# Transformer trunk: latent, gated linear and cross attention with convolutional feed-forward

A Trainium2 kernel in raw Bass, and a series of changes to it. Each change is traced through the code, then its result is given.

A setup block builds the masks, the rotary sine and cosine tables and the lower bounds, and then `nc.Fori(0, DEPTH)` runs one layer per trip with the residual `h` kept in SBUF. The tensor engine multiplies operands split into high and low parts and accumulates in the eight PSUM banks `pb`. The scalar engine evaluates the activations and copies high parts out of PSUM, while the vector engine computes low parts, normalisations, softmax scaling, the recurrent level sweep and the residual adds. Named semaphores order the engines against each other and guard the reuse of banks. Inside one engine, `link` increments a chain semaphore on an instruction and waits for that count before the engine goes on.

## The inputs

The reference program's inputs, by name, type and shape:

~~~text
x: float32 [1, 512, 1024]
mem: float32 [1, 256, 1024]
positions: int32 [1, 512]
norm_mix: float32 [2, 1024]
w_in: float32 [2, 1024, 2384]
mla_q_lat_norm: float32 [2, 256]
w_q_up: float32 [2, 256, 768]
mla_kv_lat_norm: float32 [2, 256]
w_kv_up: float32 [2, 256, 1024]
mla_q_norm: float32 [2, 192]
mla_k_norm: float32 [2, 192]
gla_w_gate: float32 [2, 16, 128]
gla_b_gate: float32 [2, 128]
gla_out_norm: float32 [2, 64]
hgrn_lb_logits: float32 [2, 256]
hgrn_out_norm: float32 [2, 64]
w_mix_out: float32 [2, 1024, 1024]
norm_ca: float32 [2, 1024]
norm_mem: float32 [2, 1024]
w_ca_q: float32 [2, 1024, 512]
w_ca_kv: float32 [2, 1024, 1024]
ca_q_norm: float32 [2, 128]
ca_k_norm: float32 [2, 128]
w_ca_out: float32 [2, 512, 1024]
norm_ffn: float32 [2, 1024]
w_ffn_in: float32 [2, 1024, 5632]
ffn_conv_w: float32 [2, 3, 2816]
ffn_conv_b: float32 [2, 2816]
w_ffn_out: float32 [2, 2816, 1024]
~~~

## The kernel

This version passes the check below. Parts that the changes do not touch are left out, as marked.

~~~python
def build_trunk(nc, A, out):
    import concourse.bass as bass
    from concourse import mybir
    from contextlib import ExitStack
    from types import SimpleNamespace
    import math
    import numpy as np
    f32, f32r, bf16 = mybir.dt.float32, mybir.dt.float32r, mybir.dt.bfloat16
    i32, u8 = mybir.dt.int32, mybir.dt.uint8
    ACT, ALU, AX = mybir.ActivationFunctionType, mybir.AluOpType, mybir.AxisListType
    P = 128
    DEPTH, D, P_IN = A.w_in.shape
    SEQ = A.x.shape[1]
    NM = A.mem.shape[1]
    NT, KD, MT = SEQ // P, D // P, NM // P
    QL, KVL = A.w_q_up.shape[1], A.w_kv_up.shape[1]
    NH = 4
    NOPE = VD = P
    QK = A.w_q_up.shape[2] // NH
    ROPE = QK - NOPE
    GDK, GDV = A.gla_w_gate.shape[2] // NH, A.gla_out_norm.shape[1]
    RANK = A.gla_w_gate.shape[1]
    HDK, HDV = A.hgrn_lb_logits.shape[1] // NH, A.hgrn_out_norm.shape[1]
    DFF = A.w_ffn_out.shape[1]
    CONV = A.ffn_conv_w.shape[1]
    FC = DFF // P
    FG = 2
    FCG = FC // FG
    EPS, MASKED, TAU, THETA, LB_FLOOR, BLOCK = 1e-6, -1e30, 16.0, 10000.0, 1e-30, 64
    C_QL, C_KVL = 0, QL
    C_ROPE = C_KVL + KVL
    C_BQ = C_ROPE + ROPE
    C_BK = C_BQ + NH * GDK
    C_BV = C_BK + NH * GDK
    C_LR = C_BV + NH * GDV
    C_BR = C_LR + RANK
    C_CQ = C_BR + NH * GDV
    C_CF = C_CQ + NH * HDK
    C_CI = C_CF + NH * HDK
    C_CG = C_CI + NH * HDV
    HALF = D // 2
    VG = NH * GDV + RANK
# ... lines 43 to 48 left out
    ROWS = at
# ... lines 50 to 54 left out
    SPREAD = at
    slabs, slab_at = [], {}
    def slab(name, nk, cols, src):
        slab_at[name] = len(slabs)
        slabs.append((nk, cols, src))
    def cut(w, k0, nk, c0, cols):
        def parts(l, dst):
            yield (dst[:, 0:nk * cols].rearrange("p (k c) -> p k c", k=nk),
                   w[l, k0 * P:(k0 + nk) * P, c0:c0 + cols].rearrange("(k p) c -> p k c", p=P))
        return parts
# ... lines 65 to 67 left out
    PAIR = 2 * QK
    def q_up_parts(n):
        def parts(l, dst):
            for k in range(2):
                src = A.w_q_up[l, k * P:(k + 1) * P, n * PAIR:(n + 1) * PAIR].rearrange("p (h x) -> p h x", h=2)
                for x0, x1 in ((0, NOPE), (NOPE, QK)):
                    d = dst[:, k * PAIR + 2 * x0:k * PAIR + 2 * x1].rearrange("p (h x) -> p h x", h=2)
                    yield d, src[:, :, x0:x1]
        return parts
    def kv_up_parts(n):
        def parts(l, dst):
            for k in range(2):
                src = A.w_kv_up[l, k * P:(k + 1) * P].rearrange("p (h x) -> p h x", h=NH)
                yield (dst[:, k * NH * P:(k + 1) * NH * P].rearrange("p (h x) -> p h x", h=NH),
                       src[:, :, n * P:(n + 1) * P])
        return parts
# ... lines 84 to 87 left out
    FEATS = [C_CF, C_CF + P, C_CQ, C_CQ + P, C_BQ, C_BK]
    for n, c in enumerate(FEATS):
        slab(("feat", n), KD, P, cut(A.w_in, 0, KD, c, P))
    TOKS = {"vg": (C_BV, VG, (3, 3, 2)), "br": (C_BR, NH * GDV, (4, 4)),
# ... lines 92 to 95 left out
    def halves(name, w, nk_all, k0=0, out_cols=HALF):
        for half in range(2):
            for n in range((nk_all + 1) // 2):
                nk = min(2, nk_all - 2 * n)
                slab((name, half, n), nk, out_cols, cut(w, k0 + 2 * n, nk, half * out_cols, out_cols))
# ... lines 101 to 110 left out
    NS = len(slabs)
    RAW, SPLIT, SLAB = 3, 3, 1024
    with ExitStack() as ctx:
        def sb(name, shape, dt=f32):
            return ctx.enter_context(nc.sbuf_tensor(name, shape, dt))
# ... lines 116 to 133 left out
        KB = 1024
        ARENA = 141 * KB + 256
        arena = sb("arena", [P, ARENA // 4])
        base = nc.sbuf_base - ARENA
        def place(name, kb, shape, dt=f32):
            size = 4 * int(np.prod(shape[1:]))
            assert int(kb * KB) + size <= ARENA, name
            return nc.alloc_sbuf_tensor_at(name, shape, dt, offset=base + int(kb * KB))
# ... lines 142 to 160 left out
        k_hat = place("k_hat", R3 + 8, [P, 3, NT, P])
        state = place("state", R3 + 14, [P, NT - 1, 512])
        o_sq = place("o_sq", R3 + 20, [P, 512])
        Q, K = place("Q", R4, [P, 3, SEQ]), place("K", R4 + 6, [P, 3, SEQ])
        decay = place("decay", R4 + 12, [P, 3, SEQ])
        decay_m = place("decay_m", R4 + 18, [P, 3, SEQ // 2])
        vg_tok = place("vg_tok", R5, [P, NT, VG])
# ... lines 168 to 192 left out
        pos_f = place("pos_f", 3, [P, NT])
        ang = place("ang", 4, [P, NT, ROPE // 2])
        turns_i = place("turns_i", 5, [P, NT, ROPE // 2], i32)
        turns = place("turns", 6, [P, NT, ROPE // 2])
        over = place("over", 7, [P, NT, ROPE // 2])
        freq = place("freq", 8, [P, ROPE // 2])
        idx_i, idx_j = place("idx_i", 9, [P, P], i32), place("idx_j", 10, [P, P], i32)
        mk = [place(f"mk{i}", 11 + i, [P, P], i32) for i in range(3)]
        pb = [ctx.enter_context(nc.psum_tensor(f"bank{i}", [P, 512], f32)) for i in range(8)]
        names = """lo_split hi_split slab_used vectors_in spread_in mem_in rows_t gains_ready chain_v chain_a
            hT_mm x_hi_done x_lo_done ss_done r_done r_diag_done r_mm r_bc_done
            lat_mm lat_evac lat_sq_done lat_hi_done lat_lo_done lat_ss_mm r_lat_done
            rope_mm rope_evac q_mm q_evac k_mm k_evac v_mm v_evac qk_ss qk_r qk_done qkT_mm qkT_evac
            feat_mm feat_evac f_sig q_silu tok_mm tok_evac lr_t lr_evac gate_mm gate_exp gate_min gate_done
            score_mm score_max score_exp probs_done probsT_mm probsT_evac pv_mm pv_hi pv_lo
            sweep_mm swept_v swept_a level_done khat_t khat_evac u_mm state_done o_mm o_evac o_ss o_r o_done yT_mm yT_hi yT_lo
            proj_mm h_added mem_ss mem_r memT_mm m_hi_done m_lo_done ckv_mm ckv_evac ck_ss ck_r ck_done ckT_mm ckT_evac
            cq_mm cq_evac cq_ss cq_r cq_done cqT_mm cqT_evac
            ffn_mm gate_ready silu_done act_ready a_hi_done a_lo_done set_up lbT""".split()
        S = SimpleNamespace(**{n: ctx.enter_context(nc.semaphore(n)) for n in names})
        raw_in = [ctx.enter_context(nc.semaphore(f"raw_in{i}")) for i in range(RAW)]
        every_sem = [vars(S)[n] for n in names] + raw_in
        x_in = ctx.enter_context(nc.semaphore("x_in"))
        stored = ctx.enter_context(nc.semaphore("stored"))
        def gain(name, n):
            c = rows_of[name][0] + n
            return gains[:, c:c + 1]
        def spread_col(name):
            c, n = spread_of[name]
            return spread[:, c:c + n]
        def nope_of(tok, t):
            return tok[:, t, :].rearrange("p (r y) -> p r y", r=2)[:, :, 0:2 * NOPE].rearrange("p r (h x) -> p r h x", h=2)
        def rope_of(tok, t):
            return tok[:, t, :].rearrange("p (r y) -> p r y", r=2)[:, :, 2 * NOPE:PAIR].rearrange("p r (h x) -> p r h x", h=2)
        def chain(eng, sem):
            count = [0]
            def link(ins):
                count[0] += 1
                ins.then_inc(sem, 1)
                eng.wait_ge(sem, count[0])
            return link
        with nc.Block() as block:
            @block.sync
            def _(sp):
                for t in range(NT):
                    sp.dma_start(h[:, t, :], A.x[0, t * P:(t + 1) * P, :]).then_inc(x_in, 16)
                sp.dma_start(pos_i[:, :], A.positions[0].rearrange("(t p) -> p t", p=P),
                             allow_slow_non_contiguous=True).then_inc(S.mem_in, 16)
                sp.dma_start(lb_rows[:, :], A.hgrn_lb_logits.rearrange("l (c p) -> (l c) p", p=P)
                             ).then_inc(S.vectors_in, 16)
# ... lines 243 to 252 left out
            def _(pe):
                pe.wait_ge(S.set_up, 1)
                pe.wait_ge(S.vectors_in, 16)
                pe.transpose(pb[0][:, 0:2 * DEPTH], lb_rows[:, :], ident[0:2 * DEPTH, 0:2 * DEPTH]
                             ).then_inc(S.lbT, 1)
            @block.scalar
            def _(eng):
                eng.wait_ge(S.gate_min, 1)
                eng.activation(lb_t[:, 2], lb_t[:, 1], ACT.Exp).then_inc(S.gate_exp, 1)
                eng.wait_ge(S.gate_done, 1)
                eng.activation(sin[:, :, :], ang[:, :, :], ACT.Sin).then_inc(S.r_done, 1)
                eng.wait_ge(S.gate_done, 2)
                eng.activation(cos[:, :, :], turns[:, :, :], ACT.Sin).then_inc(S.r_done, 1)
            @block.vector
            def _(dve):
                link = chain(dve, S.chain_a)
                dve.memset(ones[:, :], 1.0)
                dve.memset(eps_c[:, :], EPS)
                inv = (np.float32(THETA) ** (-np.arange(0, ROPE, 2, dtype=np.float32) / np.float32(ROPE))).astype(np.float32)
                for j in range(ROPE // 2 - 1):
                    dve.memset(freq[:, j:j + 1], float(inv[j]))
                link(dve.memset(freq[:, ROPE // 2 - 1:ROPE // 2], float(inv[-1])))
                dve.wait_ge(S.feat_mm, 2)
                for m, mask in pair_mask.items():
                    s = m.bit_length() - 1
                    dve.tensor_scalar(mk[0][:, :], idx_i[:, :], s, None, ALU.logical_shift_right)
                    link(dve.tensor_scalar(mk[1][:, :], idx_j[:, :], s, None, ALU.logical_shift_right))
                    link(dve.tensor_tensor(mk[2][:, :], mk[0][:, :], mk[1][:, :], ALU.subtract))
                    link(dve.tensor_scalar(mk[1][:, :], mk[2][:, :], 1.0, None, ALU.is_equal))
                    link(dve.tensor_scalar(mk[2][:, :], idx_i[:, :], s, 1, ALU.logical_shift_right, ALU.bitwise_and))
                    link(dve.tensor_tensor(mask[:, :], mk[1][:, :], mk[2][:, :], ALU.mult))
                dve.wait_ge(S.lbT, 1)
                link(dve.tensor_copy(lb_t[:, 0], pb[0][:, 0:2 * DEPTH].rearrange("p (l c) -> p c l", c=2)))
                link(dve.reduce_max(lb_t[:, 3, :, 0:1], lb_t[:, 0], AX.X))
                dve.tensor_tensor(lb_t[:, 1], lb_t[:, 0], lb_t[:, 3, :, 0:1].to_broadcast([P, 2, DEPTH]),
                                  ALU.subtract).then_inc(S.gate_min, 1)
                dve.wait_ge(S.gate_exp, 1)
                link(dve.reduce_sum(lb_t[:, 4, :, 0:1], lb_t[:, 2], AX.X))
                link(dve.reciprocal(lb_t[:, 5, :, 0:1], lb_t[:, 4, :, 0:1]))
                link(dve.tensor_tensor(lb_t[:, 6], lb_t[:, 2], lb_t[:, 5, :, 0:1].to_broadcast([P, 2, DEPTH]), ALU.mult))
                link(dve.tensor_copy(lb_t[:, 7, :, 0:1], lb_t[:, 6, :, 0:1]))
                for l in range(1, DEPTH):
                    link(dve.tensor_tensor(lb_t[:, 7, :, l:l + 1], lb_t[:, 7, :, l - 1:l], lb_t[:, 6, :, l:l + 1], ALU.add))
                link(dve.tensor_tensor(lb_all[:, :, :], lb_t[:, 7], lb_t[:, 6, :, 0:1].to_broadcast([P, 2, DEPTH]),
                                       ALU.subtract))
                dve.wait_ge(S.mem_in, 16)
                link(dve.tensor_copy(pos_f[:, :], pos_i[:, :]))
                link(dve.tensor_tensor(ang[:, :, :], pos_f[:, :].unsqueeze(2).to_broadcast([P, NT, ROPE // 2]),
                                       freq[:, :].unsqueeze(1).to_broadcast([P, NT, ROPE // 2]), ALU.mult))
                link(dve.tensor_scalar(turns_i[:, :, :], ang[:, :, :], 1 / (2 * math.pi), None, ALU.mult))
                link(dve.tensor_copy(turns[:, :, :], turns_i[:, :, :]))
                c1 = 6.28125
                c2 = float(np.float32(math.floor((2 * math.pi - c1) * 2 ** 20) / 2 ** 20))
                c3 = 2 * math.pi - c1 - c2
                for c in (c1, c2, c3):
                    link(dve.scalar_tensor_tensor(ang[:, :, :], turns[:, :, :], -c, ang[:, :, :], ALU.mult, ALU.add))
                def wrap(a):
                    for cmp, lim, turn in ((ALU.is_gt, math.pi, -2 * math.pi), (ALU.is_lt, -math.pi, 2 * math.pi)):
                        link(dve.tensor_scalar(over[:, :, :], a, lim, turn, cmp, ALU.mult))
                        link(dve.tensor_tensor(a, a, over[:, :, :], ALU.add))
                wrap(ang[:, :, :])
                link(dve.tensor_scalar(turns[:, :, :], ang[:, :, :], math.pi / 2, None, ALU.add))
                wrap(turns[:, :, :])
                bound = float(np.nextafter(np.float32(math.pi), np.float32(0)))
                dve.tensor_scalar(ang[:, :, :], ang[:, :, :], bound, -bound, ALU.min, ALU.max).then_inc(S.gate_done, 1)
                dve.tensor_scalar(turns[:, :, :], turns[:, :, :], bound, -bound, ALU.min, ALU.max).then_inc(S.gate_done, 1)
                dve.wait_ge(S.r_done, 2)
        def clear_semaphores():
            nc.all_engine_barrier()
            nums = sorted(s.num for s in every_sem)
            assert nums == list(range(nums[0], nums[0] + len(nums)))
            nc.gpsimd.sem_clear(range(nums[0], nums[-1] + 1))
            nc.all_engine_barrier()
        clear_semaphores()
        H_ADDS = 2 * NT
        ATT, R_MIX, R_CA, R_FFN, R_LAT, R_MEM = 0, 128, 140, 152, 164, 180
        R_CK, R_CQ = 186, 210
        R_QK, R_O = 260, 420
        LEVELS = (0, 1, 2, 4, 8, 16, 32, 64)
        def block_decay(m, rows_, f):
            buf = decay if m.bit_length() % 2 else decay_m
            return buf[rows_, f, 0:SEQ // m]
        layers = ctx.enter_context(ExitStack())
        layer = layers.enter_context(nc.Fori(0, DEPTH))
        with nc.Block() as block:
# ... lines 338 to 372 left out
            def _(pe):
                freed, count = {}, {}
                def mark(ins, sem):
                    ins.then_inc(sem, 1)
                    count[id(sem)] = count.get(id(sem), 0) + 1
                    return sem, count[id(sem)]
                def claim(b):
                    if b in freed:
                        pe.wait_ge(*freed[b])
                def use(name):
                    i = slab_at[name]
                    nk, cols, _ = slabs[i]
                    pe.wait_ge(S.lo_split, i + 1)
                    return [w[i % SPLIT][:, 0:nk * cols].rearrange("p (k c) -> p k c", k=nk) for w in (w_hi, w_lo)]
                def product(o, a, b, first, last):
                    (ah, al), (bh, bl) = a, b
                    pe.matmul(o, ah, bh, start=first, stop=False)
                    pe.matmul(o, ah, bl, start=False, stop=False)
                    return pe.matmul(o, al, bh, start=False, stop=last)
                def transpose_h(w):
                    if w:
# ... lines 394 to 401 left out
                def spread_r(n):
                    claim(4)
                    pe.wait_ge(S.r_diag_done, n + 1)
                    mark(pe.matmul(pb[4][:, :], ones[:, :], r_diag[:, :, :].rearrange("p t c -> p (t c)"),
                                   start=True, stop=True), S.r_mm)
                    freed[4] = (S.r_bc_done, n + 1)
                def feature_chunk(name, b, w, done, evac):
# ... lines 409 to 416 left out
                def token_group(names, b0, cols, x, k0, ready, done, evac, nt=NT):
# ... lines 418 to 420 left out
                    for n in names:
                        wh, wl = use(n)
                        for kk in range(slabs[slab_at[n]][0]):
                            if ready is not None:
                                pe.wait_ge(*ready(k))
                            for t in range(nt):
# ... lines 427 to 437 left out
                def attend(base, score, width, pv_rhs, values, pT):
                    items = NH * NT
                    for i in range(items + 3):
                        if i < items:
                            hd, t = divmod(i, NT)
                            claim(4 + i % 2)
                            mark(score(pb[4 + i % 2], hd, t), S.score_mm)
                            freed[4 + i % 2] = (S.score_exp, base + i + 1)
                        j = i - 2
                        if 0 <= j < items:
                            hd, t = divmod(j, NT)
                            b = 6 + j % 2
                            claim(b)
                            pe.wait_ge(S.probs_done, base + j + 1)
                            src = (probs if base == 0 else cprobs)[j % 2]
                            for n in range(width(t)):
                                mm = pe.transpose(pb[b][:, n * P:(n + 1) * P], src[:, n * P:(n + 1) * P], ident[:, :])
                            mark(mm, S.probsT_mm)
                            freed[b] = (S.probsT_evac, base + j + 1)
                        j = i - 3
                        if 0 <= j < items and j % NT == NT - 1:
                            hd = j // NT
                            claim(hd)
                            pe.wait_ge(S.probsT_evac, base + j + 1)
                            n_blocks = width(NT - 1)
                            for n in range(n_blocks):
                                q0 = pv_rhs(n)
                                mm = pe.matmul(pb[hd][:, q0:SEQ], values(n, hd), pT[:, n, q0:SEQ],
                                               start=(n == 0), stop=(n == n_blocks - 1))
                            mark(mm, S.pv_mm)
                            freed[hd] = (S.pv_lo, base // NT + hd + 1)
# ... lines 469 to 475 left out
                X = (x_hi, x_lo)
# ... lines 477 to 486 left out
                L = (lat_hi, lat_lo)
# ... lines 488 to 534 left out
                for li, m in enumerate(LEVELS):
                    for hh in range(2 * NH):
                        f, rows_ = (0, slice(GDK * hh, GDK * (hh + 1))) if hh < NH else \
                            (1 + (hh - NH) // 2, slice(HDK * (hh % 2), HDK * (hh % 2 + 1)))
                        claim(hh)
                        pe.wait_ge(S.level_done, 2 * li + (1 if hh < NH else 2))
                        for n in range(NT):
                            j0, j1, i0 = (n * P, (n + 1) * P, n * P) if m < 64 else (n * P, n * P + 64, n * P + 64)
# ... lines 543 to 545 left out
                        freed[hh] = (S.swept_v, 2 * NH * li + hh + 1) if m < 16 else \
                            (S.swept_a, 2 * NH * (li - 5) + hh + 1)
                pe.wait_ge(S.level_done, 2 * len(LEVELS) + 2)
                for f in range(3):
                    claim(f)
# ... lines 551 to 588 left out
                def project(name, nk, ready, x, base):
                    for half in range(2):
                        token_group([(name, half, n) for n in range((nk + 1) // 2)], 4 * half, HALF, x, 0, ready,
                                    S.proj_mm, (S.h_added, base + NT * half))
# ... lines 593 to 627 left out
                def ca_score(bank, hd, t):
                    return pe.matmul(bank[:, 0:NM], cqT[:, hd, t * P:(t + 1) * P], ckT[:, hd, :], start=True, stop=True)
# ... lines 630 to 641 left out
            def _(act_):
# ... lines 643 to 653 left out
                def ahead(name):
                    split_through(slab_at[name] + SPLIT - 1)
                def inverse_rms(dst, tmp, ss, n, done):
                    link(act_.activation(tmp, ss, ACT.Ln, bias=eps_c[:, 0:1], scale=1.0 / n))
                    act_.activation(dst, tmp, ACT.Exp, scale=-0.5).then_inc(done, 1)
                def norm(w, name, r_col):
                    for k in range(KD):
                        act_.wait_ge(S.hT_mm, w * KD + k + 1)
                        act_.activation(x_hi[:, k, :], pb[4 + k % 4][:, :], ACT.Copy, scale=gain(name, k)).then_inc(S.x_hi_done, 1)
                        if k % 2 == 1:
                            t = k // 2
                            link(act_.activation(junk[:, :], h[:, t, :], ACT.Square, accum_out=small[:, r_col + t:r_col + t + 1]))
                    inverse_rms(small[:, r_col + 8:r_col + 12], small[:, r_col + 4:r_col + 8], small[:, r_col:r_col + 4], D, S.r_done)
                def attend(base, n_keys, scale, pT, pr):
                    items = NH * NT
                    for i in range(items + 3):
                        if i < items:
                            hd, t = divmod(i, NT)
                            n = n_keys(t)
                            c = ATT + base + i
                            act_.wait_ge(S.score_max, base + i + 1)
                            if i >= 2:
                                act_.wait_ge(S.probsT_mm, base + i - 1)
                            act_.activation(pr[i % 2][:, 0:n], pb[4 + i % 2][:, 0:n], ACT.Exp, bias=small[:, c + 32:c + 33],
                                            scale=scale, accum_out=small[:, c + 64:c + 65]).then_inc(S.score_exp, 1)
                        j = i - 2
                        if 0 <= j < items:
                            hd, t = divmod(j, NT)
                            nb = n_keys(t) // P
                            act_.wait_ge(S.probsT_mm, base + j + 1)
                            if t == 0 and hd:
                                act_.wait_ge(S.pv_mm, base // NT + hd)
                            act_.activation(pT[:, 0:nb, t * P:(t + 1) * P],
                                            pb[6 + j % 2][:, 0:nb * P].rearrange("p (n q) -> p n q", n=nb),
                                            ACT.Copy).then_inc(S.probsT_evac, 1)
                        j = i - 3
                        if 0 <= j < items and j % NT == NT - 1:
                            hd = j // NT
                            act_.wait_ge(S.pv_mm, base // NT + hd + 1)
                            act_.activation(x_hi[:, hd, :], pb[hd][:, :], ACT.Copy).then_inc(S.pv_hi, 1)
# ... lines 694 to 746 left out
                link(act_.activation(K[:, 1:3, :], decay[:, 1:3, :], ACT.Sigmoid, scale=-1.0))
                act_.activation(decay[:, 1:3, :], decay[:, 1:3, :], ACT.Sigmoid).then_inc(S.f_sig, 1)
                ahead(("vg", 2))
                act_.wait_ge(S.feat_evac, 4)
                act_.activation(Q[:, 1:3, :], Q[:, 1:3, :], ACT.Silu).then_inc(S.q_silu, 1)
                def r_mix(t):
                    return small[:, R_MIX + 8 + t:R_MIX + 9 + t]
# ... lines 754 to 762 left out
                for t in range(NT):
                    act_.wait_ge(S.tok_mm, 2 * NT + t + 1)
                    act_.activation(ci_tok[:, t, :], pb[t][:, 0:256], ACT.Copy, scale=r_mix(t))
                    act_.activation(sg_tok[:, t, 256:512], pb[t][:, 256:512], ACT.Silu, scale=r_mix(t)).then_inc(S.tok_evac, 1)
                act_.wait_ge(S.gate_mm, 1)
                link(act_.activation(gate_tmp[:, :], pb[5][:, :], ACT.Abs, bias=gain("gla_b_gate", 0)))
                link(act_.activation(gate_tmp[:, :], gate_tmp[:, :], ACT.Exp, scale=-1.0))
                act_.activation(gate_tmp[:, :], gate_tmp[:, :], ACT.Ln, bias=ones[:, 0:1]).then_inc(S.gate_exp, 1)
                act_.wait_ge(S.gate_min, 1)
                act_.activation(decay[:, 0, :], decay[:, 0, :], ACT.Exp, scale=1.0 / TAU).then_inc(S.gate_done, 1)
                attend(0, lambda t: (t + 1) * P, QK ** -0.5, probsT, probs)
                act_.wait_ge(S.swept_v, 5 * 2 * NH)
# ... lines 775 to 802 left out
                for k in range(KD):
                    act_.wait_ge(S.memT_mm, k // 2 + 1)
                    act_.activation(m_hi[:, k, :], pb[4 + k // 2][:, (k % 2) * NM:(k % 2 + 1) * NM], ACT.Copy,
                                    scale=gain("norm_mem", k)).then_inc(S.m_hi_done, 1)
                act_.wait_ge(S.mem_r, 1)
                for half in range(2):
# ... lines 809 to 849 left out
            def _(dve):
                link = chain(dve, S.chain_v)
                def scaled(ap, n, col, like):
                    return small[:, col:col + n].unsqueeze(2).to_broadcast(like)
                def norm(w, name, r_col, n_spread):
                    for k in range(KD):
                        dve.wait_ge(S.x_hi_done, w * KD + k + 1)
                        dve.scalar_tensor_tensor(x_lo[:, k, :], pb[4 + k % 4][:, :], gain(name, k), x_hi[:, k, :].bitcast(f32),
                                                 ALU.mult, ALU.subtract).then_inc(S.x_lo_done, 1)
                    if n_spread is None:
                        return
                    dve.wait_ge(S.r_done, w + 1)
                    dve.tensor_tensor(r_diag[:, :, :], ident[:, :].unsqueeze(1).to_broadcast([P, NT, P]),
                                      small[:, r_col + 8:r_col + 12].unsqueeze(2).to_broadcast([P, NT, P]),
                                      ALU.mult).then_inc(S.r_diag_done, 1)
                    dve.wait_ge(S.r_mm, n_spread + 1)
                    dve.tensor_copy(r_bc[:, :], pb[4][:, :]).then_inc(S.r_bc_done, 1)
                    dve.wait_ge(S.r_bc_done, n_spread + 1)
                def attend(base, n_keys, scale, causal, pr):
                    items = NH * NT
                    for i in range(items + 3):
                        if i < items:
                            hd, t = divmod(i, NT)
                            n = n_keys(t)
                            bank = pb[4 + i % 2]
                            c = ATT + base + i
                            dve.wait_ge(S.score_mm, base + i + 1)
                            if causal:
                                link(dve.memset(bank[0:BLOCK, n - BLOCK:n], MASKED))
                            link(dve.reduce_max(small[:, c:c + 1], bank[:, 0:n], AX.X))
                            dve.tensor_scalar(small[:, c + 32:c + 33], small[:, c:c + 1], -scale, None, ALU.mult
                                              ).then_inc(S.score_max, 1)
                        j = i - 1
                        if 0 <= j < items:
                            n = n_keys(j % NT)
                            c = ATT + base + j
                            dve.wait_ge(S.score_exp, base + j + 1)
                            link(dve.reciprocal(small[:, c + 96:c + 97], small[:, c + 64:c + 65]))
                            dve.tensor_scalar(pr[j % 2][:, 0:n], pr[j % 2][:, 0:n], small[:, c + 96:c + 97], None, ALU.mult
                                              ).then_inc(S.probs_done, 1)
                        j = i - 3
                        if 0 <= j < items and j % NT == NT - 1:
                            hd = j // NT
                            dve.wait_ge(S.pv_hi, base // NT + hd + 1)
                            dve.tensor_tensor(x_lo[:, hd, :], pb[hd][:, :], x_hi[:, hd, :].bitcast(f32), ALU.subtract
                                              ).then_inc(S.pv_lo, 1)
                def add_to_h(base):
                    for half in range(2):
                        for t in range(NT):
                            dve.wait_ge(S.proj_mm, base + half * NT + t + 1)
                            c = slice(half * HALF, (half + 1) * HALF)
                            dve.tensor_tensor(h[:, t, c], h[:, t, c], pb[4 * half + t][:, :], ALU.add).then_inc(S.h_added, 1)
                link(dve.tensor_scalar(lb_floor[:, :], lb_all[:, :, bass.ds(layer, 1)].squeeze(2), 1.0, None, ALU.mult))
                dve.tensor_scalar(lb_rest[:, :], lb_floor[:, :], -1.0, 1.0, ALU.mult, ALU.add)
                link(dve.memset(small[:, 519:520], 0.0))
                link(dve.tensor_scalar(lb_floor[:, :], lb_floor[:, :], LB_FLOOR, None, ALU.max))
                dve.wait_ge(S.gains_ready, 1)
                norm(0, "norm_mix", R_MIX, 0)
                def lat_lo_part(n):
                    g_ = gain("mla_q_lat_norm", n) if n < 2 else gain("mla_kv_lat_norm", n - 2)
                    dve.wait_ge(S.lat_hi_done, n + 1)
                    dve.scalar_tensor_tensor(lat_lo[:, n, :], lat[:, n, :], g_, lat_hi[:, n, :].bitcast(f32),
                                             ALU.mult, ALU.subtract).then_inc(S.lat_lo_done, 1)
# ... lines 913 to 919 left out
                def prepare(z, t):
# ... lines 921 to 929 left out
                    for hd in range(NH):
                        for part, x, n in ((nope, 0, NOPE), (rope, NOPE, ROPE)):
                            head = part[:, hd // 2, hd % 2, :]
                            col = c + hd + (32 if x else 0)
                            last = dve.tensor_tensor_reduce(out=junk_v[:, hd, x:x + n], in0=head, in1=head, scale=1.0, scalar=0.0,
                                                            op0=ALU.mult, op1=ALU.add, accum_out=small[:, col:col + 1])
                    link(last)
                    dve.tensor_tensor(small[:, c + 64:c + 68], small[:, c:c + 4], small[:, c + 32:c + 36], ALU.add
                                      ).then_inc(S.qk_ss, 1)
                    dve.wait_ge(S.qk_r, z * NT + t + 1)
# ... lines 940 to 953 left out
                    dve.tensor_tensor(x1, rot[:, 0], rot[:, 1], ALU.subtract)
                    dve.tensor_tensor(x2, rot[:, 2], rot[:, 3], ALU.add).then_inc(S.qk_done, 1)
                    dve.wait_ge(S.qk_done, z * NT + t + 1)
                dests = [decay[:, 1, :], decay[:, 2, :], Q[:, 1, :], Q[:, 2, :], Q[:, 0, :], K[:, 0, :]]
                def feature(n):
                    dve.wait_ge(S.feat_mm, n + 1)
                    dve.scalar_tensor_tensor(dests[n], pb[n % 4][:, :], GDK ** -0.5 if n == 4 else 1.0, r_bc[:, :],
                                             ALU.mult, ALU.mult).then_inc(S.feat_evac, 1)
# ... lines 962 to 971 left out
                prepare(1, 1)
                feature(5)
                prepare(1, 2)
                prepare(1, 3)
                dve.wait_ge(S.f_sig, 1)
                for n in range(2):
                    r, fl = lb_rest[:, n:n + 1], lb_floor[:, n:n + 1]
                    dve.tensor_scalar(K[:, 1 + n, :], K[:, 1 + n, :], r, None, ALU.mult)
                    link(dve.tensor_scalar(decay[:, 1 + n, :], decay[:, 1 + n, :], r, fl, ALU.mult, ALU.add))
                    dve.tensor_scalar(decay[:, 1 + n, :], decay[:, 1 + n, :], 1.0, None, ALU.min)
                dve.wait_ge(S.feat_evac, 6)
                dve.wait_ge(S.q_silu, 1)
                link(dve.tensor_scalar(Q[:, 1:3, :], Q[:, 1:3, :], HDK ** -0.5, None, ALU.mult))
                dve.wait_ge(S.lr_t, 1)
                dve.tensor_copy(lrT[:, :], pb[4][0:RANK, :]).then_inc(S.lr_evac, 1)
                dve.wait_ge(S.gate_exp, 1)
                link(dve.tensor_scalar(decay[:, 0, :], pb[5][:, :], gain("gla_b_gate", 0), 0.0, ALU.add, ALU.min))
                dve.tensor_tensor(decay[:, 0, :], decay[:, 0, :], gate_tmp[:, :], ALU.subtract).then_inc(S.gate_min, 1)
                attend(0, lambda t: (t + 1) * P, QK ** -0.5, True, probs)
                dve.wait_ge(S.gate_done, 1)
                dve.wait_ge(S.qkT_mm, 4 * NT)
                dve.memset(state[:, 0, :], 0.0).then_inc(S.level_done, 1)
                dve.memset(state[:, 1:, :], 0.0).then_inc(S.level_done, 1)
                def next_level(li, f0, f1):
                    m = LEVELS[li]
                    if m == 0:
                        return dve.tensor_tensor(Q[:, f0:f1, :], Q[:, f0:f1, :], decay[:, f0:f1, :], ALU.mult)
                    nb = SEQ // (2 * m)
                    for f in range(f0, f1):
                        d = block_decay(m, slice(0, P), f).rearrange("p (b two) -> p b two", two=2)
                        q = Q[:, f, :].rearrange("p (b two m) -> p b two m", two=2, m=m)
                        k = K[:, f, :].rearrange("p (b two m) -> p b two m", two=2, m=m)
                        dve.tensor_tensor(q[:, :, 1, :], q[:, :, 1, :], d[:, :, 0:1].to_broadcast([P, nb, m]), ALU.mult)
                        dve.tensor_tensor(k[:, :, 0, :], k[:, :, 0, :], d[:, :, 1:2].to_broadcast([P, nb, m]), ALU.mult)
                        last = dve.tensor_tensor(block_decay(2 * m, slice(0, P), f), d[:, :, 0], d[:, :, 1], ALU.mult)
                    return last
                for li, m in enumerate(LEVELS):
                    for x in range(2):
                        dve.wait_ge(S.sweep_mm, 2 * NH * li + NH * (x + 1))
                        next_level(li, *((0, 1) if x == 0 else (1, 3))).then_inc(S.level_done, 1)
                        dve.wait_ge(S.level_done, 2 * li + x + 3)
                        if m >= 16:
                            continue
# ... lines 1015 to 1022 left out
                for n in range(NT - 1):
                    dve.wait_ge(S.u_mm, n + 1)
                    for hh in range(2 * NH):
# ... lines 1026 to 1028 left out
                        if n == 0:
                            st = dve.tensor_copy(state[r, n, c], u)
                        else:
                            st = dve.scalar_tensor_tensor(state[r, n, c], state[r, n - 1, c], block_decay(P, r, f)[:, n:n + 1],
                                                          u, ALU.mult, ALU.add)
                    st.then_inc(S.state_done, 1)
                    dve.wait_ge(S.state_done, n + 1)
# ... lines 1036 to 1041 left out
                    dve.reduce_sum(small[:, c:c + 8], sq, AX.X).then_inc(S.o_ss, 1)
                    dve.wait_ge(S.o_r, n + 1)
                    link(dve.tensor_tensor(o, o, scaled(small, 8, c + 64, [P, 8, 64]), ALU.mult))
                    g0 = spread_of["gla_out_norm"][0]
                    link(dve.tensor_tensor(o_tok[:, n, :].rearrange("p (m h x) -> p m h x", m=2, x=64),
                                           o_tok[:, n, :].rearrange("p (m h x) -> p m h x", m=2, x=64),
                                           spread[:, g0:g0 + 128].rearrange("p (m x) -> p m x", m=2).unsqueeze(2)
                                           .to_broadcast([P, 2, NH, 64]), ALU.mult))
                    dve.tensor_tensor(o_tok[:, n, :], o_tok[:, n, :], sg_tok[:, n, :], ALU.mult).then_inc(S.o_done, 1)
                for c in range(4):
                    dve.wait_ge(S.yT_hi, c + 1)
                    dve.tensor_tensor(y_lo[:, NH + c, :], pb[2 + c][:, :], y_hi[:, NH + c, :].bitcast(f32), ALU.subtract
                                      ).then_inc(S.yT_lo, 1)
                add_to_h(0)
                for k in range(KD):
                    dve.wait_ge(S.m_hi_done, k // 2 * 2 + 2)
                    dve.scalar_tensor_tensor(m_lo[:, k, :], pb[4 + k // 2][:, (k % 2) * NM:(k % 2 + 1) * NM], gain("norm_mem", k),
                                             m_hi[:, k, :].bitcast(f32), ALU.mult, ALU.subtract).then_inc(S.m_lo_done, 1)
                norm(1, "norm_ca", R_CA, None)
                dve.wait_ge(S.ckv_evac, 2 * MT)
                keys = ckv_tok[:, :, :].rearrange("p m (h x) -> p m h x", h=NH)[:, :, :, 0:P]
                link(dve.tensor_tensor(ckv_sq[:, :, :, :], keys, keys, ALU.mult))
                dve.reduce_sum(small[:, R_CK:R_CK + 8], ckv_sq[:, :, :, :].rearrange("p m h x -> p (m h) x"), AX.X).then_inc(S.ck_ss, 1)
                dve.wait_ge(S.ck_r, 1)
                link(dve.tensor_tensor(keys, keys, small[:, R_CK + 16:R_CK + 24].rearrange("p (m h) -> p m h", m=MT).unsqueeze(3)
                                       .to_broadcast([P, MT, NH, P]), ALU.mult))
                dve.tensor_tensor(keys, keys, spread_col("ca_k_norm").unsqueeze(1).unsqueeze(1).to_broadcast([P, MT, NH, P]),
                                  ALU.mult).then_inc(S.ck_done, 1)
                for t in range(NT):
                    c = R_CQ + 4 * t
                    q = cq_tok[:, t, :].rearrange("p (h x) -> p h x", h=NH)
# ... lines 1073 to 1076 left out
                for t in range(NT):
                    c = R_CQ + 4 * t
                    q = cq_tok[:, t, :].rearrange("p (h x) -> p h x", h=NH)
                    dve.wait_ge(S.cq_r, t + 1)
                    link(dve.tensor_tensor(q, q, scaled(small, NH, c + 32, [P, NH, P]), ALU.mult))
                    dve.tensor_tensor(q, q, spread_col("ca_q_norm").unsqueeze(1).to_broadcast([P, NH, P]), ALU.mult
                                      ).then_inc(S.cq_done, 1)
                attend(NH * NT, lambda t: NM, P ** -0.5, False, cprobs)
                add_to_h(H_ADDS)
                for i in range(2):
                    dve.memset(gate_in[i][:, 0:CONV - 1], 0.0)
                norm(2, "norm_ffn", R_FFN, 1)
                for g in range(FG):
                    for c in range(FCG):
                        n = g * FCG + c
                        gi, cv = gate_in[n % 2], conv[n % 2]
                        def w_(t):
                            return gain("ffn_conv_w", t * FC + n)
                        dve.wait_ge(S.ffn_mm, 2 * n + 1)
                        dve.tensor_tensor(gi[:, CONV - 1:], pb[2 * (n % 2)][:, :], r_bc[:, :], ALU.mult).then_inc(S.gate_ready, 1)
                        dve.wait_ge(S.gate_ready, n + 1)
                        link(dve.tensor_scalar(cv[:, :], gi[:, 0:SEQ], w_(0), gain("ffn_conv_b", n), ALU.mult, ALU.add))
                        for t in range(1, CONV - 1):
                            link(dve.scalar_tensor_tensor(cv[:, :], gi[:, t:t + SEQ], w_(t), cv[:, :], ALU.mult, ALU.add))
                        dve.scalar_tensor_tensor(cv[:, :], gi[:, CONV - 1:], w_(CONV - 1), cv[:, :], ALU.mult, ALU.add
                                                 ).then_inc(S.silu_done, 1)
                        dve.wait_ge(S.ffn_mm, 2 * n + 2)
                        link(dve.tensor_tensor(up_s[n % 2][:, :], pb[2 * (n % 2) + 1][:, :], r_bc[:, :], ALU.mult))
                        dve.wait_ge(S.silu_done, 2 * n + 2)
                        dve.tensor_tensor(act[n % 2][:, :], conv_silu[n % 2][:, :], up_s[n % 2][:, :], ALU.mult).then_inc(S.act_ready, 1)
                        dve.wait_ge(S.a_hi_done, n + 1)
                        dve.tensor_tensor(a_lo[:, c, :], act[n % 2][:, :], a_hi[:, c, :].bitcast(f32), ALU.subtract
# ... lines 1109 to 1114 left out
            def _(sp):
                for t in range(NT):
                    sp.dma_start(out[0, t * P:(t + 1) * P, :], h[:, t, :]).then_inc(stored, 16)
                sp.wait_ge(stored, 16 * NT)
_INS = ['x', 'mem', 'positions', 'norm_mix', 'w_in', 'mla_q_lat_norm', 'w_q_up', 'mla_kv_lat_norm', 'w_kv_up',
        'mla_q_norm', 'mla_k_norm', 'gla_w_gate', 'gla_b_gate', 'gla_out_norm', 'hgrn_lb_logits', 'hgrn_out_norm',
        'w_mix_out', 'norm_ca', 'norm_mem', 'w_ca_q', 'w_ca_kv', 'ca_q_norm', 'ca_k_norm', 'w_ca_out',
        'norm_ffn', 'w_ffn_in', 'ffn_conv_w', 'ffn_conv_b', 'w_ffn_out']
def kernel(**inputs):
    from types import SimpleNamespace
# ... lines 1125 to 1127 left out
    from concourse.bass_utils import run_bass_kernel_spmd
    nc = bacc.Bacc("TRN2", target_bir_lowering=False, num_devices=1)
    arrays, aps = {}, {}
    for name in _INS:
        a = np.ascontiguousarray(inputs[name])
        arrays[f"in_{name}"] = a
        aps[name] = nc.dram_tensor(f"in_{name}", a.shape, mybir.dt.from_np(a.dtype), kind="ExternalInput").ap()
    out = nc.dram_tensor("out_h", inputs['x'].shape, mybir.dt.float32, kind="ExternalOutput").ap()
    build_trunk(nc, SimpleNamespace(**aps), out)
    r = run_bass_kernel_spmd(nc, [arrays], core_ids=[0])
    return r.results[0]["out_h"]
~~~

## The check

Each version is built for the chip and then run in the instruction-level simulator with its race detector on. The run must end, and the outputs must be finite and agree with the reference within bounds. A version can fail by a data race (a PSUM bank conflict among them), a semaphore race, a deadlock, NaN or inf, wrong values, a read of memory that it has not written, or a refusal by the build. The simulator fills memory that was never written with NaN and refuses most reads of bytes that still belong to an earlier tile.

## Change 1, to the kernel above

~~~diff
--- before.py
+++ after.py
@@ -990,8 +990,9 @@
                 attend(0, lambda t: (t + 1) * P, QK ** -0.5, True, probs)
                 dve.wait_ge(S.gate_done, 1)
                 dve.wait_ge(S.qkT_mm, 4 * NT)
-                dve.memset(state[:, 0, :], 0.0).then_inc(S.level_done, 1)
-                dve.memset(state[:, 1:, :], 0.0).then_inc(S.level_done, 1)
+                link(dve.memset(state[:, :, :], 0.0))
+                dve.engine_nop().then_inc(S.level_done, 1)
+                dve.engine_nop().then_inc(S.level_done, 1)
                 def next_level(li, f0, f1):
                     m = LEVELS[li]
                     if m == 0:
~~~

The change replaces the two memsets of `state`, each of which incremented `level_done`, with one linked memset of all of `state` followed by two `engine_nop` instructions that each increment `level_done`. Two things are to be checked: whether all of `state` is zero before any engine passes a wait on `level_done`, and whether the `engine_nop` increments give `level_done` the counts and ordering that its waiters need.

The slices `state[:, 0, :]` and `state[:, 1:, :]` together cover middle indices 0 to `NT - 2`, which is exactly what `state[:, :, :]` names. The new memset stands behind the same waits, on `gate_done` and on `qkT_mm`. `link` increments `chain_v` when the memset completes and makes the vector engine wait for that count. The count lives in `count[0]`, so increments and thresholds of later links move up together. Neither `dve.engine_nop()` issues before all of `state` is zero.

Each nop adds 1, so `level_done` starts the sweep at 2. At `li` 0 the tensor engine waits for 1 when `hh < NH` and for 2 otherwise. Each of the 8 levels adds two through `next_level`, giving 18, the value of `2 * len(LEVELS) + 2`.

The Trainium skill's VectorE page says an ENGINE_NOP does reach the engine, and its PSUM page calls that queue strict FIFO with engine-attached updates firing on completion. The increments therefore come behind the completed memset and the vector work queued before it.

Verdict: it passes the check.

Result: the version passed the check.

## Change 2, on top of change 1

This one passes the check and is taken as given; later changes start from it.

~~~diff
--- before.py
+++ after.py
@@ -1091,6 +1091,8 @@
                     for c in range(FCG):
                         n = g * FCG + c
                         gi, cv = gate_in[n % 2], conv[n % 2]
+                        def tap(t):
+                            return gain("ffn_conv_w", t * FC), n
                         def w_(t):
                             return gain("ffn_conv_w", t * FC + n)
                         dve.wait_ge(S.ffn_mm, 2 * n + 1)
~~~

## Change 3, on top of change 2

~~~diff
--- before.py
+++ after.py
@@ -278,7 +278,7 @@
                     dve.tensor_scalar(mk[0][:, :], idx_i[:, :], s, None, ALU.logical_shift_right)
                     link(dve.tensor_scalar(mk[1][:, :], idx_j[:, :], s, None, ALU.logical_shift_right))
                     link(dve.tensor_tensor(mk[2][:, :], mk[0][:, :], mk[1][:, :], ALU.subtract))
-                    link(dve.tensor_scalar(mk[1][:, :], mk[2][:, :], 1.0, None, ALU.is_equal))
+                    dve.tensor_scalar(mk[1][:, :], mk[2][:, :], 1.0, None, ALU.is_equal)
                     link(dve.tensor_scalar(mk[2][:, :], idx_i[:, :], s, 1, ALU.logical_shift_right, ALU.bitwise_and))
                     link(dve.tensor_tensor(mask[:, :], mk[1][:, :], mk[2][:, :], ALU.mult))
                 dve.wait_ge(S.lbT, 1)
@@ -306,13 +306,15 @@
                 c3 = 2 * math.pi - c1 - c2
                 for c in (c1, c2, c3):
                     link(dve.scalar_tensor_tensor(ang[:, :, :], turns[:, :, :], -c, ang[:, :, :], ALU.mult, ALU.add))
-                def wrap(a):
+                def wrap(a, first):
+                    if not first:
+                        pass
                     for cmp, lim, turn in ((ALU.is_gt, math.pi, -2 * math.pi), (ALU.is_lt, -math.pi, 2 * math.pi)):
                         link(dve.tensor_scalar(over[:, :, :], a, lim, turn, cmp, ALU.mult))
                         link(dve.tensor_tensor(a, a, over[:, :, :], ALU.add))
-                wrap(ang[:, :, :])
+                wrap(ang[:, :, :], True)
                 link(dve.tensor_scalar(turns[:, :, :], ang[:, :, :], math.pi / 2, None, ALU.add))
-                wrap(turns[:, :, :])
+                wrap(turns[:, :, :], False)
                 bound = float(np.nextafter(np.float32(math.pi), np.float32(0)))
                 dve.tensor_scalar(ang[:, :, :], ang[:, :, :], bound, -bound, ALU.min, ALU.max).then_inc(S.gate_done, 1)
                 dve.tensor_scalar(turns[:, :, :], turns[:, :, :], bound, -bound, ALU.min, ALU.max).then_inc(S.gate_done, 1)
~~~

The change removes `link` from the `is_equal` instruction in the mask loop and gives `wrap` a parameter `first` whose only branch is `pass`. Two things are to be checked: whether `mk[2]` has been read in full by `is_equal` before the next instruction overwrites it, and whether `mk[1]` is complete when the multiply into `mask` reads it.

In the mask loop the subtraction into `mk[2]` is linked, so `is_equal` starts with `mk[2]` complete and reads all of it. The next instruction shifts `idx_i` and writes all of `mk[2]`. With `link` gone, `is_equal` increments nothing and no wait stands between the two.

The Trainium skill's VectorE page says the DRAIN between two vector ops is not a data-visibility fence, and that a next op that is not held starts before the pipe has emptied. Both ops take full 128-partition tiles and immediates, so their quadrants match and the second is not held. The overwrite of `mk[2]` is therefore unordered against the read of `mk[2]`.

For `mk[1]`, `is_equal` writes it, and the linked write of `mk[2]` follows in the FIFO queue. The multiply into `mask` comes behind that link's wait, with one vector op between, so it finds `mk[1]` complete. The unordered overwrite of `mk[2]` remains, already for the first mask, and it is a data race.

Verdict: it fails with a data race.

Result: the version failed with a data race.

~~~text
RaceCondition: Single-core race (core 0)
WRITE(mk2_120) without proper synchronization with prior op READ(mk2_120) which is DVE instruction #38, but this WRITE is only synchronized with DVE instructions through #37.
Prior Instruction I-196 : DVE TensorScalarPtr wait:S[chain_a]>=3 out=[dt.int32@mk1_119_set:[[128, 128], [1, 128]]] in=[dt.int32@mk2_120_set:[[128, 128], [1, 128]], 1] op0=AluOpType.is_equal reverse0=False op1=AluOpType.bypass reverse1=False apply_transpose=False is_tensor_scalar_addr=False is_scalar_tensor_tensor=False is_tensor_tensor_scan=False negate_second_output=False 
[cut]
~~~

## Change 4, on top of change 2

~~~diff
--- before.py
+++ after.py
@@ -306,13 +306,15 @@
                 c3 = 2 * math.pi - c1 - c2
                 for c in (c1, c2, c3):
                     link(dve.scalar_tensor_tensor(ang[:, :, :], turns[:, :, :], -c, ang[:, :, :], ALU.mult, ALU.add))
-                def wrap(a):
+                def wrap(a, first):
+                    if not first:
+                        pass
                     for cmp, lim, turn in ((ALU.is_gt, math.pi, -2 * math.pi), (ALU.is_lt, -math.pi, 2 * math.pi)):
                         link(dve.tensor_scalar(over[:, :, :], a, lim, turn, cmp, ALU.mult))
                         link(dve.tensor_tensor(a, a, over[:, :, :], ALU.add))
-                wrap(ang[:, :, :])
+                wrap(ang[:, :, :], True)
                 link(dve.tensor_scalar(turns[:, :, :], ang[:, :, :], math.pi / 2, None, ALU.add))
-                wrap(turns[:, :, :])
+                wrap(turns[:, :, :], False)
                 bound = float(np.nextafter(np.float32(math.pi), np.float32(0)))
                 dve.tensor_scalar(ang[:, :, :], ang[:, :, :], bound, -bound, ALU.min, ALU.max).then_inc(S.gate_done, 1)
                 dve.tensor_scalar(turns[:, :, :], turns[:, :, :], bound, -bound, ALU.min, ALU.max).then_inc(S.gate_done, 1)
@@ -984,8 +986,9 @@
                 link(dve.tensor_scalar(Q[:, 1:3, :], Q[:, 1:3, :], HDK ** -0.5, None, ALU.mult))
                 dve.wait_ge(S.lr_t, 1)
                 dve.tensor_copy(lrT[:, :], pb[4][0:RANK, :]).then_inc(S.lr_evac, 1)
+                dve.wait_ge(S.gate_mm, 1)
+                link(dve.tensor_scalar(decay[:, 0, :], pb[5][:, :], gain("gla_b_gate", 0), 0.0, ALU.add, ALU.min))
                 dve.wait_ge(S.gate_exp, 1)
-                link(dve.tensor_scalar(decay[:, 0, :], pb[5][:, :], gain("gla_b_gate", 0), 0.0, ALU.add, ALU.min))
                 dve.tensor_tensor(decay[:, 0, :], decay[:, 0, :], gate_tmp[:, :], ALU.subtract).then_inc(S.gate_min, 1)
                 attend(0, lambda t: (t + 1) * P, QK ** -0.5, True, probs)
                 dve.wait_ge(S.gate_done, 1)
@@ -1055,7 +1058,7 @@
                                       ).then_inc(S.yT_lo, 1)
                 add_to_h(0)
                 for k in range(KD):
-                    dve.wait_ge(S.m_hi_done, k // 2 * 2 + 2)
+                    dve.wait_ge(S.m_hi_done, k + 1)
                     dve.scalar_tensor_tensor(m_lo[:, k, :], pb[4 + k // 2][:, (k % 2) * NM:(k % 2 + 1) * NM], gain("norm_mem", k),
                                              m_hi[:, k, :].bitcast(f32), ALU.mult, ALU.subtract).then_inc(S.m_lo_done, 1)
                 norm(1, "norm_ca", R_CA, None)
~~~

The change gives `wrap` a flag with no effect, moves the vector engine's read of `pb[5]` ahead of its `gate_exp` wait behind a new `gate_mm` wait, and lowers the `m_hi_done` threshold to `k + 1`. Two things are to be checked: whether the vector engine's read of `pb[5]` is ordered against the scalar engine's, and whether each `m_lo` step's read of `pb[4 + k // 2]` is ordered likewise.

The scalar engine executes `act_.wait_ge(S.gate_mm, 1)` and then reads all of `pb[5]` in its `ACT.Abs` activation. The vector engine now executes `dve.wait_ge(S.gate_mm, 1)` and reads all of `pb[5]` to write `decay[:, 0, :]`. One count of `gate_mm` releases both. `gate_exp` is incremented by the third activation, behind the linked Abs, but the vector engine waits for it only after its read. `pb[5]` is 512 fp32 per partition, 2048 bytes, so both reads cover one bank in all four quadrants. The Trainium skill's PSUM page counts two engines on one bank and quadrant as a collision, reads against reads included. Nothing orders this pair.

`m_hi` steps 0 and 1 read the two halves of `pb[4]`, and both are released by `memT_mm` at 1. A threshold of 1 lets the vector engine read `pb[4]` for `k` 0 while the scalar engine reads it for `k` 1. This second fault lies behind the first `attend`, the level sweep and `add_to_h(0)`, so bank 5 is met first.

Verdict: it fails with a data race.

Result: the version failed with a data race.

~~~text
PsumBankConflict: PSUM bank conflict (core 0): Activation READ(bank5) and the earlier DVE READ(bank5) both use PSUM bank 5, partitions 0-31, and nothing orders them: the earlier instruction is DVE instruction #342 and engine Activation is only synchronized with DVE instructions through #341. Two engines may not access one 2048-byte PSUM bank within the same 32-partition quadrant at the same time, reads included and whether or not their bytes overlap (here partitions 0-127 on DVE and 0-127 on Activation): the bank is one single-ported RAM per partition and the hardware does not arbitrate. On trn2 the NEFF runs to completion and NRT reports TRAINIUM_NC_ERROR_TYPE_PSUM_COLLISION (NRT_EXEC_COMPLETED_WITH_ERR, code 1004), a colliding read can return corrupted data and a colliding Activation or DVE write is mostly dropped; measured for every pairing of a PE write, an Activation read or write and a DVE read or write in one block, clean across quadrants and across banks. Order the two with a semaphore wait, or put them on different banks. (neuron-cc's scheduler fences such pairs, in a pass concourse does not run; Tile serializes the accesses to each PSUM bank.)
[cut]
~~~
